# A change to a kernel

A Trainium2 kernel in raw Bass. Each change is traced through the code before it is run; then its result is given, and at the end why.

## The inputs

From the reference program:

~~~python
D_MODEL = 1024
BATCH = 1
SEQ = 1024
DEPTH = 2
GRID_W = 64
CTX_LEN = 256
F32 = jnp.float32
ALPHA = (2.0 * DEPTH) ** 0.25
BETA = (8.0 * DEPTH) ** -0.25
LN_EPS = 1e-5
NORM_EPS = 1e-6
NEG = -1e30
GLA_HEADS = 4
GLA_DK = 64
GLA_DV = 128
GLA_RANK = 16
GLA_TAU = 16.0
GLA_CHUNK = 64
NA_HEADS = 8
NA_DH = 64
NA_KH = 8
NA_KW = 16
ML_HEADS = 4
ML_DQK = 64
ML_DV = 128
ML_CHUNK = 64
SW_HEADS = 8
SW_KV_HEADS = 2
SW_DH = 64
SW_WINDOW = 128
SW_BLOCK = 128
ROPE_BASE = 10000.0
GLA_W = GLA_HEADS * GLA_DV
NA_W = NA_HEADS * NA_DH
ML_W = ML_HEADS * ML_DV
SW_W = SW_HEADS * SW_DH
EVEN_SPLITS = (GLA_HEADS * GLA_DK, GLA_HEADS * GLA_DK, GLA_W, GLA_W, 2 * GLA_RANK, NA_W, NA_W, NA_W, NA_W)
ODD_SPLITS = (ML_HEADS * ML_DQK, ML_HEADS * ML_DQK, ML_W, ML_W, 4 * ML_HEADS, SW_W, SW_KV_HEADS * SW_DH, SW_KV_HEADS * SW_DH, SW_W)
EVEN_IN = sum(EVEN_SPLITS)
ODD_IN = sum(ODD_SPLITS)
EVEN_OUT = GLA_W + NA_W
ODD_OUT = ML_W + SW_W
N_EVEN = (DEPTH + 1) // 2
N_ODD = DEPTH // 2
def setup_inputs(seed: int = 0) -> dict:
    key = jax.random.key(seed)
    ks = jax.random.split(key, 20)
    def nrm(k, shape, scale):
        return jax.random.normal(k, shape, F32) * scale
    ml_base = jnp.stack([jnp.full((ML_HEADS,), -1.0, F32), jnp.linspace(3.0, 6.0, ML_HEADS, dtype=F32)])
    return {
        'x': nrm(ks[0], (BATCH, SEQ, D_MODEL), 1.0),
        'c': nrm(ks[1], (BATCH, D_MODEL), 1.0),
        'ctx': nrm(ks[2], (BATCH, CTX_LEN, D_MODEL), 1.0),
        'c_ctx': nrm(ks[3], (D_MODEL,), 1.0),
        'w_ada': nrm(ks[4], (DEPTH, D_MODEL, 3 * D_MODEL), 0.5 * D_MODEL ** -0.5),
        'b_ada': nrm(ks[5], (DEPTH, 3 * D_MODEL), 0.02),
        'ln_g': 1.0 + nrm(ks[6], (DEPTH, D_MODEL), 0.02),
        'ln_b': nrm(ks[7], (DEPTH, D_MODEL), 0.02),
        'w_in_even': nrm(ks[8], (N_EVEN, D_MODEL, EVEN_IN), D_MODEL ** -0.5),
        'w_out_even': nrm(ks[9], (N_EVEN, EVEN_OUT, D_MODEL), BETA * EVEN_OUT ** -0.5),
        'gla_gate_w': nrm(ks[10], (N_EVEN, 2, GLA_RANK, GLA_HEADS * GLA_DK), GLA_RANK ** -0.5),
        'gla_gate_b': 2.0 + nrm(ks[11], (N_EVEN, 2, GLA_HEADS * GLA_DK), 0.1),
        'gla_norm_g': 1.0 + nrm(ks[12], (N_EVEN, GLA_W), 0.02),
        'na_rpb': nrm(ks[13], (N_EVEN, NA_HEADS, 2 * NA_KH - 1, 2 * NA_KW - 1), 0.1),
        'w_in_odd': nrm(ks[14], (N_ODD, D_MODEL, ODD_IN), D_MODEL ** -0.5),
        'w_out_odd': nrm(ks[15], (N_ODD, ODD_OUT, D_MODEL), BETA * ODD_OUT ** -0.5),
        'ml_gate_b': ml_base[None, None] + nrm(ks[16], (N_ODD, 2, 2, ML_HEADS), 0.1),
        'ml_norm_g': 1.0 + nrm(ks[17], (N_ODD, ML_W), 0.02),
        'sw_sink': nrm(ks[18], (N_ODD, SW_HEADS), 0.5),
    }
def setup_inputs(seed=0):
    import zlib
    import numpy as np
    out = dict(_drawn_inputs(seed))
    spreads = {}
    factors = {'ctx': 3.936,
     'c_ctx': 3.433,
     'b_ada': 6.716,
     'gla_gate_w': 4.282,
     'gla_gate_b': 8.0,
     'gla_norm_g': 38.57,
     'na_rpb': 64.0,
     'ml_norm_g': 60.042,
     'sw_sink': 64.0}
    for name, (base, spread) in spreads.items():
        noise = np.random.default_rng([zlib.crc32(name.encode()), seed]).standard_normal(out[name].shape)
        drawn = base * np.exp(spread * noise) if base else spread * noise
        out[name] = jnp.asarray(drawn.astype(out[name].dtype))
    for name, factor in factors.items():
        out[name] = (out[name] * factor).astype(out[name].dtype)
    return out
~~~

## The kernel

This version passes the check below. Parts that the changes do not touch are left out, as marked.

~~~python
from collections import namedtuple
from contextlib import ExitStack
import numpy as np
import concourse.bass as bass
from concourse import mybir
ALU = mybir.AluOpType
ACT = mybir.ActivationFunctionType
AX_X = mybir.AxisListType.X
F32 = mybir.dt.float32
P = 128
D = 1024
KT = D // P
LAT = 1024
CTX = 256
T = CTX + LAT
# ... lines 16 to 44 left out
VG = 8 * 3 + CT
GATE_ROWS = 64
WBUFS = 5
CHUNKS_ALL = [(0, CTX), (CTX, 512), (CTX + 512, 512)]
# ... lines 49 to 62 left out
TILE_PAIRS = ((("gate", 1, 4), ("gate", 1, 5)), (("sw", 0, "q"), ("sw", 1, "q")), (("gate", 1, 6), ("gate", 1, 7)),
              (("gate", 1, 0), ("gate", 1, 1)), (("sw", 2, "q"), ("sw", 3, "q")), (("gate", 1, 2), ("gate", 1, 3)))
# ... lines 65 to 117 left out
BEHIND = ("rope", "vgather", "gate_sums", "token_parts", "token_last", "tile_sum", "quarter_gated", "quarter_turned")
def interleave(main, filler):
# ... lines 120 to 136 left out
    def both_banks():
        return 0 < done < len(units) and any(x[0] == "pair" and x[3] and x[2] in (6, 4) for x in units[done])
# ... lines 139 to 198 left out
def project(kind, dest, chunks):
    out = []
    for t0, n in chunks:
        bank, stage = Slot(), Slot()
        out += [("mm", kind, dest, t0, n, bank, stage, part) for part in range(4)]
        if dest in ("rq", "kk") and t0 >= CTX:
# ... lines 205 to 209 left out
def values(group, j):
    return project((group, j, "v0"), "vt", [(t0, 2 * P) for t0 in range(0, T, 2 * P)])
# ... lines 212 to 232 left out
    out, at = [], 0
# ... lines 234 to 238 left out
        at = to
# ... lines 240 to 313 left out
    kind = TILE_PAIRS[g][0]
    return kind[0] == "gate" and not early_gate(*kind[1:])
def pair_products(gs, following=None):
    out, behind = [], []
    for n, g in enumerate(gs):
# ... lines 319 to 321 left out
        rows = [[("pair", g, m, part, slot[m], stage.get(m))] for m in PRODUCTS for part in range(2)]
        rows[0] += behind
        name = "quarter_gated" if TILE_PAIRS[g][0][0] == "gate" else "quarter_turned"
        places = {2: 7, 5: 10, 4: 13} if name == "quarter_gated" else {2: 6, 5: 10, 4: 12}
        for m, at in places.items():
# ... lines 327 to 329 left out
        after = gs[n + 1] if n + 1 < len(gs) else following
# ... lines 331 to 344 left out
    out, at, used = [], 0, 0
    for n, e in enumerate(ends):
        out += products[at:e]
        at = e
# ... lines 349 to 355 left out
def cut_after(steps, n):
    at = [i for i, x in enumerate(steps) if x[0] == "pair"][n]
    return steps[:at], steps[at:]
ROW_PARTS = ((0, CTX + 512), (CTX + 512, T))
def make_schedule():
# ... lines 361 to 381 left out
    q, k, v = project(("ml", 0, "q"), "q", CHUNKS_LAT), project(("ml", 0, "k"), "k", CHUNKS_ALL), values("ml", 0)
# ... lines 383 to 387 left out
    q = project(("ml", 1, "q"), "q", CHUNKS_LAT)
# ... lines 389 to 391 left out
    k, v = project(("ml", 1, "k"), "k", CHUNKS_ALL), values("ml", 1)
    vv, kk = project(("sw", 0, "v"), "vv", CHUNKS_ALL), project(("sw", 0, "k"), "kk", CHUNKS_ALL)
    first = k[:4] + v[:8] + k[4:8] + vv[:4] + k[8:] + v[8:] + vv[4:]
    for x in range(4):
        first.insert(12 + 8 * x, ("token_parts", 1, x))
    second = kk + [("tile_sum", 0, x) for x in range(3)]
    early, behind = pair_products((0, 1, 2), 3)
    third = second[-3:] + sum(early, [])
    at = third.index(next(x for x in third if x[0] == "pair" and x[2] == 6))
    third[at:at] = [("token_last", 1, k) for k in range(4)]
# ... lines 402 to 406 left out
    turned = [x[0] for x in three].index("quarter_turned") + 1
# ... lines 408 to 414 left out
        at = last.index(("top", ("att", 1, j, i), unit_of(("att", 1, j, i)), 1)) + 1
# ... lines 416 to 424 left out
    for n, st in enumerate(s):
        if st[0] == "pair":
            last_use[st[4]] = n
    for n, st in enumerate(s):
# ... lines 429 to 443 left out
        at = {"mm": 5, "ada": 3, "ada_turn": 3, "lin_turn": 2, "rows_turn": 2, "gate0": 2, "gate_sums": 2, "gates": 3, "gates_sum": 3, "fast": 5, "pair": 4}.get(st[0])
        if at is not None and st[at] is not None:
            fresh, slot = st[at] not in banks, st[at]
            st[at] = banks.setdefault(st[at], len(banks))
            if fresh:
# ... lines 449 to 453 left out
                if st[0] == "pair":
                    in_use[b] = last_use[slot]
            elif st[0] == "pair":
                BANK_TURN[BANK_OF[st[at]]] = n
        if st[0] in ("mm", "rope"):
            staged = st[2] == "gate" or (st[2] in ("rq", "kk") and st[3] >= CTX)
# ... lines 460 to 462 left out
        if st[0] == "pair" and st[5] is not None:
            st[5] = stages.setdefault(st[5], len(stages))
        if st[0] in ("quarter_gated", "quarter_turned"):
# ... lines 466 to 473 left out
for _s in SCHEDULE:
    for _k in ([("ada", _s[1], _f) for _f in _s[2]] if _s[0] == "ada" else [_s[1]] if _s[0] == "mm" else
               list(TILE_PAIRS[_s[1]]) if _s[0] == "tile_sum" and _s[2] == 0 else
               [("out", _s[1], 2 * _s[3] + (_s[4] == 4), _s[2])] if _s[0] == "fast" and _s[4] in (1, 4) else []):
        if _k not in FIRST and _k != ("lr",) and _k not in PLAN:
            PLAN += [_k, (*_k[:2], "v1")] if _k[2:] == ("v0",) else [_k]
# ... lines 480 to 489 left out
LAST_STAGES = [sorted([s[6] for s in SCHEDULE[:[x[:2] for x in SCHEDULE].index(("fast", l))]
                       if s[0] == "mm" and s[7] == 0 and s[6] is not None]
                      + [s[5] for s in SCHEDULE[:[x[:2] for x in SCHEDULE].index(("fast", l))]
                         if s[0] == "pair" and s[3] == 0 and s[5] is not None])[-2:] for l in range(DEPTH)]
def pair_slot(kind):
    order = [("gla", 0), ("gla", 1), ("na", 0), ("na", 1), ("na", 2), ("na", 3), ("ml", 0), ("ml", 1),
             ("sw", 0), ("sw", 1), ("sw", 2), ("sw", 3)]
    n = order.index(kind[:2])
    return n % 2, (order[n - 2] if n >= 2 else None)
def readers(pair):
    if pair[0] in ("gla", "ml"):
        return [("lin_pe", pair[0] == "ml", pair[1]), ("lin_dve", pair[0] == "ml", pair[1])]
    return [("att_pe", int(pair[0] == "sw"), pair[1])]
def before(uid, n=1):
# ... lines 504 to 527 left out
    def at(self, key):
        name, value = self.known[key] if self.known is not None else ("vector_done", 1)
        return self.sems[name], value
# ... lines 531 to 537 left out
def build(nc, a, known):
    with ExitStack() as stack:
# ... lines 540 to 545 left out
        at, up = c.at, c.up
        hT = sb("hT", [P, KT, T])
        yT = sb("yT", [P, KT, T])
        weights = sb("weights", [P, WBUFS, KT, P])
        pair = sb("pair", [P, 2, 2 * T + VG * P])
# ... lines 551 to 581 left out
        def pq(slot):
            return pair[:, slot, 0:T]
        def pk(slot):
            return pair[:, slot, T:2 * T]
        def pv(slot):
            return pair[:, slot, 2 * T:2 * T + NT * 2 * VW].rearrange("p (t h w) -> p t h w", t=NT, h=2)
        def pg(slot):
            return pair[:, slot, 2 * T:].rearrange("p (c n) -> p c n", n=P)
# ... lines 590 to 593 left out
        def lin_slot(l, p):
            return pair_slot(("ml" if l else "gla", p))[0]
        def att_slot(l, j):
            return pair_slot(("sw" if l else "na", j))[0]
# ... lines 598 to 642 left out
        def lin(at, n=2):
# ... lines 644 to 703 left out
        def raw_tile(l, f):
# ... lines 705 to 708 left out
            return pair[:, slot, o:o + D]
# ... lines 710 to 712 left out
        def token_part(m, k):
# ... lines 714 to 716 left out
            if m == 4 and k == 2:
                ap, k = pair[:, 1, 2 * T + VG * P - HALF:], 0
# ... lines 719 to 723 left out
        def half_at(x):
            return slice(CTX + x * HALF, CTX + (x + 1) * HALF)
        def tile_of(g, x):
            return weights[:, WEIGHT_AT[TILE_PAIRS[g][x]] % WBUFS, :, :]
        def rotated_queries(j):
            return pair[:, 0, 2 * T - CTX:3 * T - CTX] if j == 1 else pq(j % 2)
# ... lines 730 to 732 left out
        def token_sum(l, ps, m):
# ... lines 734 to 739 left out
            elif ps == 0:
                ap = (pair[:, 0, 4 * D:5 * D], pair[:, 1, 4 * D:5 * D], kvT[:, 0:D])[x]
# ... lines 742 to 758 left out
        first_at = ([yT[:, :, :].rearrange("p k t -> p (k t)")[:, x * D:(x + 1) * D] for x in range(8)]
                    + [work[:, x * D:(x + 1) * D] for x in range(4)]
                    + [pair[:, 1, x * D:(x + 1) * D] for x in range(4)])
# ... lines 762 to 784 left out
        def _(sp):
# ... lines 786 to 837 left out
            def gather_values(j):
# ... lines 839 to 847 left out
                sp.dma_start(pg(slot)[:, 24:26, :], a["values"][j, 0:CTX, :].rearrange("(t p) n -> p t n", p=P)).then_inc(
                    *up(f"values_loaded{j % 2}", ("filled", "na", j, "v"), by=16))
# ... lines 850 to 854 left out
            def load_x(k):
                if k < KT:
                    sp.dma_start(hT[:, k, :], a["xT"][k]).then_inc(*up(f"x_loaded{k}", ("x", k), by=16))
# ... lines 858 to 870 left out
            for s in SCHEDULE:
# ... lines 872 to 876 left out
                if s[0] == "mm" and LAST_PRODUCT.get(s[1]) == s:
                    load_weights(WEIGHT_AT[s[1]] + WBUFS + (s[1][2:] == ("v0",)))
                if s[0] == "fast" and s[4] == 1:
                    load_residuals(RESID_AT[(s[1], 2 * s[3] + 1, FAST[s[1]][s[2]][0])] + 3, s[1])
                if s[0] == "pair" and s[2] == 3 and s[3]:
# ... lines 882 to 938 left out
        def _(pe):
# ... lines 940 to 967 left out
            def s_early(k):
                pe.wait_ge(*at(("modulated", k)))
                for n, w in enumerate(("q", "k")):
                    if k == 0:
                        pe.wait_ge(*at(("weight", n)))
                    for t0, m in CHUNKS_ALL:
                        last = nc.tensor.matmul(early_bank(w, t0), weights[:, n, k, :], hT[:, k, t0:t0 + m],
# ... lines 975 to 1019 left out
            def s_mm(kind, dest, t0, n, u, stage, part):
                w = WEIGHT_AT.get(kind)
                src = yT if dest == "out" else hT
                if part == 0:
# ... lines 1024 to 1027 left out
                    if kind[:2] == ("ml", 0):
# ... lines 1029 to 1034 left out
                if dest in ("vt", "vv", "v"):
                    runs = [(x, k) for x in range(n // P) for k in range(KT)]
                    lo, hi = sorted((w % WBUFS, (w + 1) % WBUFS))
                    for x, k in runs[part * len(runs) // 4:(part + 1) * len(runs) // 4]:
                        tokens = hT[:, k, t0 + x * P:t0 + (x + 1) * P]
# ... lines 1040 to 1075 left out
            def s_pair(g, m, part, u, stage):
                one, two = tile_of(g, 0), tile_of(g, 1)
                left = {1: one[:, 0:4], 6: sum_two, 2: one[:, 4:8], 7: two[:, 0:4], 5: sum_one, 4: two[:, 4:8], 3: one[:, 4:8]}[m]
                if part == 0:
# ... lines 1080 to 1084 left out
                    if m == 6:
                        pe.wait_ge(*at(("token_parts", 1, 3)))
# ... lines 1087 to 1091 left out
                    if m == 7:
                        pe.wait_ge(*at(("token_last", 1, 3)))
# ... lines 1094 to 1100 left out
                for k in range(2 * part, 2 * part + 2):
                    if m in (6, 5, 4):
                        right = token_part(m, k)
                    else:
                        right = halves(hT[:, k + (4 if m in (2, 3) else 0), half_at(m in (7, 3))])
                    begins = k == 0 and (m in (1, 6, 7, 5) or (m == 4 and not kept_apart(g)))
                    last = nc.tensor.matmul(to, left[:, k, :], right, start=begins, stop=(k == 3), skip_group_check=True)
                if part:
                    used = {4: 1, 3: 0}.get(m)
                    done(last, ("pair", g, m), *([("weight_used", WEIGHT_AT[TILE_PAIRS[g][used]])] if used is not None else []))
            def s_gates(t0, n, u, stage):
# ... lines 1112 to 1115 left out
                for k in range(KT):
                    rows = slice(32 * (k % 4), 32 * (k % 4) + 32)
                    last = nc.tensor.matmul(PJ[BANK_OF[u]][rows, 0:n], tables[:, GATES_AT + 32 * k:GATES_AT + 32 * (k + 1)],
                                            hT[:, k, t0:t0 + n], start=(k < 4), stop=(k >= 4))
# ... lines 1120 to 1125 left out
            def s_scores(uid, unit):
                _, l, j, i = uid
                if i == 0:
                    for w in (("rq",) if l else ("q", "k")):
                        pe.wait_ge(*at(("filled", "sw" if l else "na", j, w)))
                    if l:
                        pe.wait_ge(*at(("filled", "sw", 0, "kk")))
                        pe.wait_ge(*at(("filled", "sw", 0, "vv")))
# ... lines 1134 to 1174 left out
            def s_pv(uid, unit):
                _, l, j, i = uid
                vals = kvV[:, :, :] if l else pg(att_slot(l, j))
                if l == 0 and i == 0:
                    pe.wait_ge(*at(("filled", "na", j, "v")))
# ... lines 1180 to 1193 left out
            def s_gate0(x, u):
                if x == 0:
                    pe.wait_ge(*at(("filled_lr",)))
                    pe.wait_ge(*at(("loaded", "consts")))
                    for w in ("q", "k"):
                        pe.wait_ge(*at(("filled", "gla", 0, w)))
# ... lines 1200 to 1207 left out
            def s_ml_keys(q):
                p, i = q["p"], q["i"]
                if i == 0:
                    for w in ("q", "k", "v0"):
                        pe.wait_ge(*at(("filled", "ml", p, w)))
# ... lines 1213 to 1269 left out
                        last = nc.tensor.matmul(out_of(1, h, x), buf(q, "at")[:, o:o + P], pv(lin_slot(1, p))[:, t, h, 0:VW],
                                                start=False, stop=True, skip_group_check=True)
# ... lines 1272 to 1306 left out
                            last = nc.tensor.matmul(out_of(l, h, x)[r, :], buf(q, "at")[r, o:o + CHUNK],
                                                    pv(lin_slot(l, p))[r, t, h, 0:P], start=False,
                                                    stop=False, skip_group_check=True)
                done(last, ("inside", l, p, i))
            def s_lin_chunk(q, n):
# ... lines 1312 to 1315 left out
                if n == 0 and i == 0:
                    pe.wait_ge(*at(("filled", "gla", p, "v0")))
# ... lines 1318 to 1364 left out
            part = {"setup": s_setup, "ada": s_ada, "ada_turn": s_ada_turn, "early": s_early,
                    "mm": s_mm, "fast": s_fast, "gates": s_gates, "gates_sum": s_gates_sum, "scores": s_scores,
                    "ptrans": s_ptrans, "pv": s_pv, "gate0": s_gate0, "pair": s_pair,
# ... lines 1368 to 1375 left out
        def _(dve):
            V = nc.vector
            def link(ins, *keys):
                ins.then_inc(*up("vector_done", *keys))
                dve.wait_ge(*c.last("vector_done"))
# ... lines 1381 to 1409 left out
            def s_modulate(k):
                dve.wait_ge(*at(("x", k)))
                for w, (t0, n) in ((1, (0, CTX)), (0, (CTX, LAT))):
                    link(V.tensor_scalar(hT[:, k, t0:t0 + n], hT[:, k, t0:t0 + n], mods[:, 0, 8 + k, w:w + 1],
                                         mods[:, 0, k, w:w + 1], ALU.mult, ALU.add),
                         *([] if w else [("modulated", k)]))
            def s_mm(kind, dest, t0, n, u, stage, part):
# ... lines 1417 to 1419 left out
                if dest == "vt":
# ... lines 1421 to 1424 left out
                    link(V.tensor_copy(value_tiles(kind, t0), two_tiles(u)), ("proj_free", u),
                         *([("filled", *kind)] if t0 + n == T else []))
# ... lines 1427 to 1440 left out
                elif dest == "out":
# ... lines 1442 to 1446 left out
                    link(V.scalar_tensor_tensor(out=hT[:, f, t0:t0 + n], in0=ps, scalar=mods[:, l, 16 + f, w:w + 1],
                                                in1=x_stage[i % 4][:, 0:n], op0=ALU.mult, op1=ALU.add),
                         ("proj_free", u), ("resid_used", i))
                    if f:
                        link(V.tensor_tensor(total(t0, n), hT[:, 0, t0:t0 + n] if f == 1 else total(t0, n),
                                             hT[:, f, t0:t0 + n], ALU.add), ("total", l, f, t0))
            def s_wsum(l, g, x):
# ... lines 1454 to 1457 left out
                elif x == 1:
                    link(V.tensor_tensor(a21, a11, a21, ALU.subtract))
                elif x == 2:
                    link(V.tensor_tensor(a11, a22, a11, ALU.subtract))
                else:
                    link(V.tensor_tensor(a12, a12, a11, ALU.subtract), ("wsum", l, g))
            def s_tsum(l, ps, x):
                t0, n = FAST[l][ps]
                b11, b12, b21, b22 = (yT[:, k:k + 4, t:t + n] for k in (0, 4) for t in (t0, t0 + n))
                t1, t2, t4 = (token_sum(l, ps, m) for m in (5, 6, 4))
                if x == 0:
                    if l == 0:
                        dve.wait_ge(*at(("att_pe", 0, 3)))
                    link(V.tensor_tensor(t1, b12, b11, ALU.subtract))
                elif x == 1:
                    link(V.tensor_tensor(t2, b22, t1, ALU.subtract))
                elif x == 2:
                    link(V.tensor_tensor(b12, b22, b12, ALU.subtract))
                else:
                    link(V.tensor_tensor(t4, b21, t2, ALU.subtract), ("tsum", l, ps))
            def s_fast(l, ps, g, m, u):
# ... lines 1479 to 1491 left out
                def total_of(f):
                    link(V.tensor_tensor(total(t0, 2 * n), hT[:, 0, t0:t0 + 2 * n] if f == 1 else total(t0, 2 * n),
                                         hT[:, f, t0:t0 + 2 * n], ALU.add),
# ... lines 1495 to 1505 left out
                elif m == 7:
# ... lines 1507 to 1509 left out
                    add(hT[:, f2, t0 + n:t0 + 2 * n], u3, f2, 1, res22)
                elif m == 2:
                    add(hT[:, f1, t0:t0 + n], ps_, f1, 0, res11, ("proj_free", u))
                elif m == 3:
                    add(hT[:, f1, t0 + n:t0 + 2 * n], ps_, f1, 1, res12, ("proj_free", u), ("resid_used", r1))
                    if g:
                        total_of(f1)
                elif m == 4:
                    add(hT[:, f2, t0:t0 + n], ps_, f2, 0, res21, ("proj_free", u), ("resid_used", r2))
                    total_of(f2)
            def s_rope(kind, dest, t0, n, u, stage):
                dve.wait_ge(*at(("staged", stage)))
                if kind == ("sw", 0, "k") and t0 == CTX:
                    dve.wait_ge(*at(("tables",)))
                st = vstage[:, stage % 2, 0:n]
                if dest == "kk":
                    dst, key = kvT[:, t0:t0 + n], ("filled", "sw", 0, "kk")
                else:
                    slot, prev = pair_slot(kind)
                    for r in readers(prev) if t0 == CTX else []:
                        dve.wait_ge(*at(r))
                    dst, key = pq(slot)[:, t0:t0 + n], ("filled", "sw", kind[1], "rq")
                lo = t0 - CTX
                link(V.stream_shuffle(dst, st, [(r + 16) % 32 for r in range(32)]))
                link(V.tensor_tensor(dst, dst, tables[:, LAT + lo:LAT + lo + n], ALU.mult))
                link(V.tensor_tensor(st, st, tables[:, lo:lo + n], ALU.mult))
                link(V.tensor_tensor(dst, dst, st, ALU.add), ("stage_used", stage), *([key] if t0 + n == T else []))
            def rotate(kind, t0, n, st, stage, scale):
                dst, lo = rotated_queries(kind[1])[:, t0:t0 + n], t0 - CTX
                link(V.stream_shuffle(dst, st, [(r + 16) % 32 for r in range(32)]))
                link(V.scalar_tensor_tensor(out=dst, in0=dst, scalar=scale, in1=tables[:, LAT + lo:LAT + lo + n],
                                            op0=ALU.mult, op1=ALU.mult))
                link(V.scalar_tensor_tensor(out=st, in0=st, scalar=scale, in1=tables[:, lo:lo + n],
                                            op0=ALU.mult, op1=ALU.mult))
                link(V.tensor_tensor(dst, dst, st, ALU.add), ("stage_used", stage), ("rotated", *kind, t0),
                     *([("filled", "sw", kind[1], "rq")] if (t0 + n == T) != bool(kind[1] % 2) else []))
            def s_pair(g, m, part, u, stage):
                if not part:
                    return
                ps = PJ[BANK_OF[u]][:, 0:HALF]
                if m == 1:
                    return
                dve.wait_ge(*at(("pair", g, m)))
                if m == 6:
                    dve.wait_ge(*at(("first_copied", g)))
                    link(V.tensor_tensor(upper, ps, upper, ALU.add), ("proj_free", u))
                    return
                if m == 7:
                    link(V.tensor_tensor(lower, ps, upper, ALU.add), *([("third_made", g)] if kept_apart(g) else [("proj_free", u)]))
                    return
                tile, half = QUARTER_OF[m]
                kind, t0 = TILE_PAIRS[g][tile], CTX + half * HALF
                other = upper if m == 3 or (m == 4 and kept_apart(g)) else lower
                free = [("quarter", g, m)] + ([("proj_free", u)] if m != 5 else [])
                if kind[0] == "sw":
                    if m != 2:
                        dve.wait_ge(*at(("stage_used", stage - 2)))
                        link(V.tensor_tensor(vstage[:, stage % 2, 0:HALF], ps, other, ALU.add), *free)
                elif not kept_apart(g):
                    y = yT[:, kind[2], half_at(half)]
                    if m == 2:
                        link(V.tensor_copy(y, ps), *free)
                    else:
                        link(V.tensor_tensor(y, ps, other, ALU.add), *free)
                elif m == 2:
                    y = yT[:, kind[2], half_at(half)]
                    dve.wait_ge(*at(("y_turned", kind[1], kind[2])))
                    dve.wait_ge(*at(("exp_read", g, 2)))
# ... lines 1578 to 1583 stand in the diff
                if kind[1] < 2:
                    for r in readers(("ml", 0)):
                        dve.wait_ge(*at(r))
                else:
                    dve.wait_ge(*at(("att_pe", 1, 0)))
                    for r in readers(("ml", 1)):
                        dve.wait_ge(*at(r))
                if m == 2:
                    dve.wait_ge(*at(("staged", stage)))
                rotate(kind, CTX + half * HALF, HALF, vstage[:, stage % 2, 0:HALF], stage, QSCALE)
            def s_quarter_gated(g, m, stage):
                tile, half = QUARTER_OF[m]
                _, l, f = TILE_PAIRS[g][tile]
                if not kept_apart(g):
                    return
                t0 = CTX + half * HALF
                e, y = vstage[:, stage % 2, 0:HALF], yT[:, f, half_at(half)]
                dve.wait_ge(*at(("staged", stage)))
                if m != 2:
                    dve.wait_ge(*at(("y_turned", l, f)))
                    link(V.tensor_tensor(y, y, upper if m == 3 else lower, ALU.mult))
                link(V.tensor_tensor(y, y, e, ALU.mult), ("gated", l, f, t0), ("stage_used", stage), ("gated_quarter", g, m))
            def s_top(uid, unit, hh):
                _, l, j, i = uid
                st = stat[:, number(uid) % 4, :]
                dve.wait_ge(*at(("scores", uid)))
                lo, n = unit_cols(unit)
                if before(uid, 3):
                    dve.wait_ge(*at(("turned", before(uid, 3), turned_by(before(uid, 3), hh))))
                if l == 0 and i == 0:
                    dve.wait_ge(*at(("bias", j, hh)))
                table = (const("band") if l or unit.box is None else
                         tables[:, hh * BIAS:(hh + 1) * BIAS])[:, unit.bias:unit.bias + n]
                least = col("sink_neg", j + 4 * hh) if l else HIGHEST
                link(V.tensor_tensor_reduce(prob(uid, hh)[:, 0:n], score_bank[hh][:, lo:lo + n], table, -1.0,
                                            least, ALU.add, ALU.min, st[:, hh:hh + 1]),
                     ("softmax_max", uid, hh), *([("softmax_dve", uid)] if hh else []))
            def s_recip(uid, unit):
                st = stat[:, number(uid) % 4, :]
                dve.wait_ge(*at(("softmax_act", uid, 1)))
                if uid[1]:
                    link(V.tensor_tensor(st[:, 2:4], st[:, 2:4], st[:, 4:6], ALU.add))
                link(V.reciprocal(st[:, 6:8], st[:, 2:4]), ("recip", uid))
            def s_ptrans(uid, unit, g):
                _, l, j, i = uid
                if g % 2:
                    dve.wait_ge(*at(("turned", uid, g)))
                    if before(uid, 2):
                        dve.wait_ge(*at(("pv", before(uid, 2))))
                    n = len(turn_groups(unit)[g]) * P
                    link(V.tensor_copy(prob_t[i % 2][:, 512 * g:512 * g + n], TP[1][:, 0:n]), ("pt", uid, g))
            def s_pv(uid, unit):
                _, l, j, i = uid
                dve.wait_ge(*at(("pv", uid)))
                if l:
                    dve.wait_ge(*at(("sums_gated", uid)))
                at_col = 2 * len(unit.chunks) * P
# ... lines 1641 to 1645 left out
            def s_gate_sums(x, u):
# ... lines 1647 to 1650 left out
                link(V.scalar_tensor_tensor(out=g, in0=gate_bank(x, u), scalar=0.0,
                                            in1=gate_temp[x % 2][:, 0:n], op0=ALU.min, op1=ALU.subtract), ("g", x),
# ... lines 1653 to 1681 left out
                link(V.tensor_tensor(two(buf(q, "at")), attended(), two(weigh(q)), ALU.mult), ("attend_done", 1, p, i))
# ... lines 1683 to 1694 left out
            def s_lin_mul(q):
# ... lines 1696 to 1708 left out
                if l == 0:
                    if i == 0:
                        for w in ("q", "k"):
                            dve.wait_ge(*at(("filled", "gla", p, w)))
# ... lines 1713 to 1734 left out
                link(V.tensor_tensor(two(buf(q, "at")), of_two(2), by_heads(q, "mask"), ALU.mult), ("attend_done", l, p, i))
# ... lines 1736 to 1796 left out
            def s_rows(part):
# ... lines 1798 to 1810 left out
                link(V.scalar_tensor_tensor(out=R[1][:, lo:hi], in0=R[1][:, lo:hi], scalar=0.0, in1=R[2][:, lo:hi],
                                            op0=ALU.min, op1=ALU.subtract))
# ... lines 1813 to 1832 left out
                link(V.tensor_tensor(R[0], R[0], R[2], ALU.subtract))
                u = rows2[:, 0, :]
                uc = u.rearrange("p (c n) -> p c n", n=P)
                link(V.tensor_tensor(u, R[2], R[3], ALU.subtract))
                m = rowm[:, :].unsqueeze(2).broadcast_to([GATE_ROWS, n, P])
                link(V.tensor_tensor(rows2[:, 1, :].rearrange("p (c n) -> p c n", n=P), uc, m, ALU.add))
                for r, e in ((f, P - 1), (b, 0)):
                    ul = uc[r, :, e:e + 1].broadcast_to([32, n, P])
                    link(V.tensor_tensor(C[6][r, :, :], C[0][r, :, :], ul, ALU.add), *([("rows_dve",)] if e == 0 else []))
            def s_centre(l, ci, f):
                t0, n = NORMS[l][ci]
                if f == 0:
                    dve.wait_ge(*at(("sum", l, t0)))
                    link(V.tensor_scalar(mean_neg[:, 0:n], sum_bank(t0)[:, 0:n], -1.0 / D, None, ALU.mult))
                if tail(l, ci):
                    if f % 2 == 0:
                        h = hT[:, f:f + 2, t0:t0 + n]
                        link(V.tensor_tensor(h, h, mean_neg[:, 0:n].unsqueeze(1).broadcast_to([P, 2, n]), ALU.add),
                             ("centred", l, ci, f), ("centred", l, ci, f + 1))
                    return
                h = hT[:, f, t0:t0 + n]
                link(V.tensor_tensor(h, h, mean_neg[:, 0:n], ALU.add), ("centred", l, ci, f))
                if f >= 2:
                    add_square(l, ci, f - 1)
            def add_square(l, ci, f):
                if tail(l, ci):
                    return
                t0, n = NORMS[l][ci]
                dve.wait_ge(*at(("square", l, ci, f)))
                link(V.tensor_tensor(total(t0, n), total(t0, n), sq_stage[f % 2][:, 0:n], ALU.add),
                     ("square_used", l, ci, f))
            def s_square_sum(l, ci):
                add_square(l, ci, KT - 1)
            def s_scale(l, ci, f):
                t0, n = NORMS[l][ci]
                dve.wait_ge(*at(("rstd", l, ci)))
                if tail(l, ci):
                    if f % 2 == 0:
                        h = hT[:, f:f + 2, t0:t0 + n]
                        link(V.tensor_tensor(h, h, rstd[:, 0:n].unsqueeze(1).broadcast_to([P, 2, n]), ALU.mult),
                             ("scaled", l, ci, f), ("scaled", l, ci, f + 1))
                    for g in range(TAIL_ACT, KT) if f == KT - 1 else ():
                        link(V.tensor_scalar(yT[:, g, t0:t0 + n], hT[:, g, t0:t0 + n], col("ln_g", 8 + g), col("ln_b", 8 + g),
                                             ALU.mult, ALU.add), ("x_after", l, ci, g))
                    return
                h = hT[:, f, t0:t0 + n]
                if l:
                    link(V.scalar_tensor_tensor(out=h, in0=h, scalar=col("ln_g", 8 + f), in1=rstd[:, 0:n], op0=ALU.mult,
                                                op1=ALU.mult), ("scaled", l, ci, f))
                else:
                    link(V.tensor_tensor(yT[:, f, t0:t0 + n], h, rstd[:, 0:n], ALU.mult), ("scaled", l, ci, f))
            def s_blend():
                scale, shift = mods[:, 1, 8:16, :], mods[:, 1, 0:8, :]
                g, b = (col(x, 0, KT).unsqueeze(2).broadcast_to([P, KT, 2]) for x in ("ln_g", "ln_b"))
                link(V.tensor_tensor(blend[:, 0, :, :], scale, g, ALU.mult))
                link(V.tensor_tensor(blend[:, 1, :, :], scale, b, ALU.mult))
                link(V.tensor_tensor(blend[:, 1, :, :], blend[:, 1, :, :], shift, ALU.add), ("blend",))
            def s_next(ci, f):
                t0, n = NORMS[0][ci]
                dve.wait_ge(*at(("h1_made", ci, f)))
                y = yT[:, f, t0:t0 + n]
# ... lines 1894 to 1900 stand in the diff
                    "lin_attend": s_lin_attend, "lin_keys": s_lin_keys, "lin_chunk": s_lin_chunk, "lin_out": s_lin_out, "lin_norm": s_lin_norm, "rows": s_rows,
                    "centre": s_centre, "square_sum": s_square_sum, "scale": s_scale, "blend": s_blend, "next": s_next}
            for s in SCHEDULE:
                if s[0] in part:
                    part[s[0]](*s[1:])
        @block.scalar
        def _(act):
            def link(ins, *keys):
                ins.then_inc(*up("scalar_done", *keys))
                act.wait_ge(*c.last("scalar_done"))
            def run(out, in_, func, keys=(), **kw):
                link(nc.scalar.activation(out, in_, func, **kw), *keys)
            def s_setup():
                nc.scalar.preload_act_table_set("natural_log_exp_and_others")
                act.wait_ge(*at(("loaded", "cols")))
                run(rstat[:, :], col("cond", 0, 16), ACT.Exp, [("cond_exp",)], scale=-1.0)
            def s_gates(t0, n, u, stage):
                act.wait_ge(*at(("proj", u)))
                act.wait_ge(*at(("stage_used", stage - 2)))
                run(vstage[:, stage % 2, 0:n], PJ[BANK_OF[u]][:, 0:n], ACT.Copy, [("staged", stage), ("proj_free", u)])
            def s_gates_sum(t0, n, u, stage):
                act.wait_ge(*at(("proj", u)))
                for ci in norms_of(t0, n):
                    act.wait_ge(*at(("first_spill", ci)))
                for k in range(2):
                    r = slice(k * GATE_ROWS, (k + 1) * GATE_ROWS)
                    run(yT[0:GATE_ROWS, k, t0:t0 + n], PJ[BANK_OF[u]][r, 0:n], ACT.Identity,
                        [("proj_free", u), ("gates_filled", t0 + n)] if k else [],
                        bias=cols[r, COLS["gate_b"][0]:COLS["gate_b"][0] + 1])
            def s_early_copy():
                def copy(w, t0, n, keys=()):
                    run((pq if w == "q" else pk)(0)[:, t0:t0 + n], early_bank(w, t0), ACT.Copy, keys,
                        scale=QSCALE if w == "q" else 1.0)
                act.wait_ge(*at(("early", "q")))
                for t0, n in CHUNKS_LAT:
                    copy("q", t0, n)
                act.wait_ge(*at(("early", "k")))
                copy("q", 0, CTX, [("filled", "gla", 0, "q")])
                for t0, n in CHUNKS_ALL:
                    copy("k", t0, n, [("filled", "gla", 0, "k")] if t0 + n == T else [])
            def s_mm(kind, dest, t0, n, u, stage, part):
                if part != 3:
                    return
                ps = PJ[BANK_OF[u]][:, 0:n]
                if dest == "out":
                    return
                if dest == "vt":
                    return
                act.wait_ge(*at(("proj", u)))
                if stage is not None:
                    if stage >= 2:
                        act.wait_ge(*at(("stage_used", stage - 2)))
                    else:
                        act.wait_ge(*at(("weight_used", "lr")))
                    st = vstage[:, stage % 2, 0:n]
                    if dest == "gate":
                        run(st, ps, ACT.Exp, [("gate_read", stage)], scale=-1.0)
# ... lines 1958 to 1974 left out
                elif dest == "vv":
                    act.wait_ge(*at(("sum", 0, LAST)))
                    run(kvV[:, t0 // P:(t0 + n) // P, :], ps.rearrange("p (t n) -> p t n", n=P), ACT.Copy,
                        [("proj_free", u)] + ([("filled", "sw", 0, "vv")] if t0 + n == T else []))
                elif dest == "kk":
                    act.wait_ge(*at(("lin_pe", False, 1)))
                    run(kvT[:, t0:t0 + n], ps, ACT.Copy, [("proj_free", u)])
                else:
# ... lines 1983 to 1988 left out
                    scaled = dest == ("k" if kind[0] == "ml" else "q")
                    run(dst, ps, ACT.Copy, [("proj_free", u)] + ([("filled", *kind)] if t0 + n == T else []),
                        scale=QSCALE if scaled else 1.0)
            def s_pair(g, m, part, u, stage):
# ... lines 1993 to 1995 left out
                if m == 1:
                    act.wait_ge(*at(("pair", g, 1)))
# ... lines 1998 to 2002 left out
                if kind[0] == "sw" and m != 2:
# ... lines 2004 to 2006 left out
                if kind[0] == "sw":
                    act.wait_ge(*at(("pair", g, 2)))
                    run(e, ps, ACT.Copy, [("staged", stage), ("proj_free", u)])
                    return
                if not kept_apart(g):
                    act.wait_ge(*at(("quarter", g, m)))
                    src = yT[:, kind[2], half_at(QUARTER_OF[m][1])]
                elif m == 2:
                    act.wait_ge(*at(("pair", g, 2)))
# ... lines 2016 to 2126 left out
            def s_centre(l, ci, f):
                t0, n = NORMS[l][ci]
                act.wait_ge(*at(("centred", l, ci, f)))
                if tail(l, ci):
                    if f % 2 == 0:
                        run(tail_squares[:, f:f + 2, 0:n], hT[:, f:f + 2, t0:t0 + n], ACT.Square,
# ... lines 2133 to 2136 left out
                run(sq_stage[f % 2][:, 0:n] if f else total(t0, n), hT[:, f, t0:t0 + n], ACT.Square, [("square", l, ci, f)])
            def s_rstd(l, ci):
                n = NORMS[l][ci][1]
                act.wait_ge(*at(("square_sum", l, ci)))
                run(rstd[:, 0:n], square_bank(ci)[:, 0:n], ACT.Ln, scale=1.0 / D, bias=col("eps", 0))
                run(rstd[:, 0:n], rstd[:, 0:n], ACT.Exp, [("rstd", l, ci)], scale=-0.5)
            def s_scale(l, ci, f):
                t0, n = NORMS[l][ci]
                act.wait_ge(*at(("scaled", l, ci, f)))
                if l == 0:
                    parts = [(1, 0, CTX), (0, CTX, n)] if t0 == 0 else [(0, t0, t0 + n)]
                    for w, lo, hi in parts:
                        run(hT[:, f, lo:hi], yT[:, f, lo:hi], ACT.Identity,
                            ([("h1_made", ci, f)] + ([("h1", ci)] if f == KT - 1 else [])) if w == 0 else [],
                            scale=blend[:, 0, f, w:w + 1], bias=blend[:, 1, f, w:w + 1])
                    return
                if tail(l, ci) and f >= TAIL_ACT:
                    return
                scale = {"scale": col("ln_g", l * 8 + f)} if tail(l, ci) else {}
                run(yT[:, f, t0:t0 + n], hT[:, f, t0:t0 + n], ACT.Identity, [("x_after", l, ci, f)],
                    bias=col("ln_b", l * 8 + f), **scale)
            part = {"setup": s_setup, "early_copy": s_early_copy, "mm": s_mm, "fast": s_fast, "pair": s_pair, "gates": s_gates, "gates_sum": s_gates_sum, "exp": s_exp, "ptrans": s_ptrans,
                    "gate0": s_gate0, "lin_scale": s_lin_scale, "ml_mask": s_ml_mask, "lin_square": s_lin_square, "lin_turn": s_lin_turn,
                    "rows": s_rows, "rows_exp": s_rows_exp, "rows_turn": s_rows_turn,
                    "centre": s_centre, "rstd": s_rstd, "scale": s_scale}
            for s in SCHEDULE:
                if s[0] in part:
                    part[s[0]](*s[1:])
        @block.gpsimd
        def _(pool):
            def s_ptrans(uid, unit, g):
                if uid[1] and g == len(turn_groups(unit)) - 1:
                    _, l, j, i = uid
                    t0 = max(x[0] for x in CHUNKS_LAT if x[0] <= unit.t * P)
                    pool.wait_ge(*at(("pt", uid, g)))
                    pool.wait_ge(*at(("gate_early", 4 + j, t0)))
                    at_col = 2 * len(unit.chunks) * P
                    sums = prob_t[i % 2][:, at_col:at_col + P]
                    pool.tensor_tensor(sums, sums, unit_tokens(yT[:, 4 + j, :], unit), ALU.mult).then_inc(
                        *up("pool_done", ("sums_gated", uid)))
            def s_recip(uid, unit):
                pool.wait_ge(*at(("recip", uid)))
                if before(uid, 2):
                    two_back = before(uid, 2)
                    pool.wait_ge(*at(("turned", two_back, len(turn_groups(unit_of(two_back))) - 1)))
                sums = stat[:, number(uid) % 4, 6:8].unsqueeze(2).broadcast_to([P, 2, DH])
                pool.tensor_copy(sums_wide[uid[3] % 2].rearrange("p (h n) -> p h n", h=2), sums).then_inc(
                    *up("pool_done", ("sums_wide", uid)))
            def linked(ins, *keys):
                ins.then_inc(*up("pool_done", *keys))
                pool.wait_ge(*c.last("pool_done"))
            def s_token_parts(l, k):
                if k == 0:
                    pool.wait_ge(*at(("rows_turned", NT - 2)))
                    pool.wait_ge(*at(("gates_filled", T)))
                    for ci in range(len(NORMS[0])):
                        pool.wait_ge(*at(("h1", ci)))
                b11, b12, b21, b22 = (halves(hT[:, f, half_at(x)]) for f in (k, k + 4) for x in range(2))
# ... lines 2195 to 2205 stand in the diff
                if x == 0:
                    pool.wait_ge(*at(("weight", WEIGHT_AT[TILE_PAIRS[g][1]])))
                    if g:
                        pool.wait_ge(*at(("pair", g - 1, 5)))
                    else:
                        pool.wait_ge(*at(("rows_stored",)))
                    linked(pool.tensor_tensor(sum_one, a21, a22, ALU.add), ("tile_sum", g, 0))
                elif x == 1:
                    pool.wait_ge(*at(("weight", WEIGHT_AT[TILE_PAIRS[g][0]])))
                    linked(pool.tensor_tensor(a21, a11, a21, ALU.subtract), ("tile_sum", g, 1))
                elif x == 2:
                    if g:
                        pool.wait_ge(*at(("pair", g - 1, 6)))
                    linked(pool.tensor_tensor(sum_two, sum_one, a11, ALU.subtract), ("tile_sum", g, 2))
                else:
                    pool.wait_ge(*at(("pair", g, 2)))
                    linked(pool.tensor_tensor(a12, a12, sum_two, ALU.subtract), ("tile_sum", g, 3))
            def s_quarter_gated(g, m, stage):
                tile, half = QUARTER_OF[m]
                f = TILE_PAIRS[g][tile][2]
                if kept_apart(g):
                    return
                e, y = vstage[:, stage % 2, 0:HALF], yT[:, f, half_at(half)]
# ... lines 2229 to 2235 stand in the diff
    return c.new
def constants():
    i = np.arange(P)
    s, t = i[:, None], i[None, :]
    near, far = s % CHUNK <= t[:, 0:CHUNK], s % CHUNK >= t[:, 0:CHUNK]
    parts = {
        "ident": np.eye(P), "ones": np.ones((P, P)),
        "reset": np.broadcast_to(np.arange(512) % CHUNK > 0, (P, 512)) * 1.0,
        "mask": np.concatenate([near, far, near], 1) * 1.0,
        "add": np.where(np.concatenate([s <= t, s >= t, s <= t], 1), 0.0, NEG),
        "band": np.concatenate([np.zeros((P, CTX)), np.where(t >= s, 0.0, NEG), np.zeros((P, P)),
                                np.where(t <= s, 0.0, NEG), np.zeros((P, CTX))], 1),
    }
    out = np.zeros((P, CONST_W), np.float32)
    for name, (o, n) in CONST.items():
        out[:, o:o + n] = parts[name]
    return out
def layer1_tables(w_odd):
    out = np.zeros((P, TABLES_W), np.float32)
    out[:, GATES_AT:GATES_AT + 32 * KT].reshape(P, KT, 32)[:, :, 0:16] = \
        w_odd[:, 1536:1552].reshape(KT, P, 16).transpose(1, 0, 2)
    for g in range(4):
        for r in range(16):
            out[32 * g + r, GATES_SUM_AT + (0, 64, 32, 96)[r // 4] + r % 4] = 1.0
    nf = DH // 4
    freqs = (np.float32(10000.0) ** (-np.arange(nf, dtype=np.float32) / np.float32(nf))).astype(np.float32)
    pos = np.arange(LAT)
    for r in range(P):
        where = (pos // GRID_W if r % DH < DH // 2 else pos % GRID_W).astype(np.float32)
        ang = (where * freqs[r % 16]).astype(np.float32)
        out[r, 0:LAT] = np.cos(ang)
        out[r, LAT:2 * LAT] = -np.sin(ang) if r % 32 < 16 else np.sin(ang)
    return out
def weight_tiles(w):
    we, wo_e, wod, wo_o, wa = w["w_in_even"][0], w["w_out_even"][0], w["w_in_odd"][0], w["w_out_odd"][0], w["w_ada"]
    order = np.concatenate([np.r_[j * DH:(j + 1) * DH, (4 + j) * DH:(5 + j) * DH] for j in range(4)])
    wo_o = np.concatenate([wo_o[:512], wo_o[512:][order]])
    def spread(src, starts, width):
        out = np.zeros((D, P), np.float32)
        for to, fr in starts:
            out[:, to:to + width] = src[:, fr:fr + width]
        return out
    def columns(kind):
        k = kind[0]
        if k == "ada":
            return wa[kind[1]][:, kind[2] * P:(kind[2] + 1) * P]
        if k == "lr":
            return spread(we, [(0, 1536), (16, 1552)], 16)
        if k in ("gla", "ml"):
            src, p = (we if k == "gla" else wod), kind[1]
            o = {"q": p * P, "k": 256 + p * P, "v0": 512 + 256 * p, "v1": 640 + 256 * p}[kind[2]]
            return src[:, o:o + P]
        if k == "na":
            o = {"q": 1568, "k": 2080, "v": 2592}[kind[2]] + kind[1] * P
            return we[:, o:o + P]
        if k == "sw":
            if kind[2] == "q":
# ... lines 2293 to 2365 left out
~~~

## The check

Each version is built for the chip and then run in the instruction-level simulator with its race detector on. The run must end, and the outputs must be finite and agree with the reference within bounds. A version can fail by a data race, a semaphore race, a deadlock, NaN or inf, wrong values, a read of memory that it has not written, or a refusal by the build. The simulator fills memory that was never written with NaN and refuses most reads of bytes that still belong to an earlier tile. The race detector takes semaphore waits and drains, with what follows from them, as order. Queue order serves between TensorE's matmuls and transposes, except in the row-tile case below; on another engine it does not order a compute instruction's write after an earlier compute instruction's read, whatever the distance. It also counts as data races, when nothing orders them, two engines on one PSUM bank and 32-partition quadrant, reads included; two matmuls from different row tiles of one tiling mode into one bank and quadrant; and two Pool instructions in which different Q7 cores both read or both write the same 16 partitions, the cores being counted from each operand's start partition. A wait on an engine's compute instruction covers its earlier compute instructions. Most reads of SBUF or PSUM bytes last written under another tensor's name are refused, padding included.

## Change 1, to the kernel above

~~~diff
--- before.py
+++ after.py
@@ -1578,6 +1578,12 @@
                     link(V.tensor_tensor(y, y, ps, ALU.mult), *free)
                 else:
                     link(V.tensor_tensor(upper if m == 3 else lower, ps, other, ALU.add), *free)
+            def s_token_last(l, k):
+                for kind in (("ml", 1, "q"), ("ml", 1, "k"), ("sw", 0, "kk"), ("ml", 1, "v0"), ("sw", 0, "vv")):
+                    dve.wait_ge(*at(("filled", *kind)))
+                dve.wait_ge(*at(("token_parts", l, k)))
+                b12, b22 = (hT[:, f, half_at(1)] for f in (k, k + 4))
+                link(V.tensor_tensor(b12, b22, b12, ALU.subtract), ("token_last", l, k))
             def s_quarter_turned(g, m, stage):
                 tile, half = QUARTER_OF[m]
                 kind = TILE_PAIRS[g][tile]
@@ -1894,7 +1900,7 @@
                 link(V.tensor_scalar(y, y, col("ln_g", f), col("ln_b", f), ALU.mult, ALU.add), ("x_after", 0, ci, f))
             part = {"setup": s_setup, "ada": s_ada, "ada_turn": s_ada_turn,
                     "modulate": s_modulate, "mm": s_mm, "fast": s_fast, "wsum": s_wsum, "tsum": s_tsum,
-                    "pair": s_pair, "quarter_gated": s_quarter_gated, "quarter_turned": s_quarter_turned,
+                    "pair": s_pair, "token_last": s_token_last, "quarter_gated": s_quarter_gated, "quarter_turned": s_quarter_turned,
                     "rope": s_rope, "top": s_top, "recip": s_recip, "ptrans": s_ptrans, "pv": s_pv,
                     "gate_sums": s_gate_sums, "lin_scale": s_lin_scale, "lin_mul": s_lin_mul, "ml_keys": s_ml_keys,
                     "ml_mask": s_ml_mask, "ml_attend": s_ml_attend, "ml_update": s_ml_update,
@@ -2195,11 +2201,6 @@
                 linked(pool.tensor_tensor(token_part(5, k), b12, b11, ALU.subtract))
                 linked(pool.tensor_tensor(token_part(6, k), b22, token_part(5, k), ALU.subtract))
                 linked(pool.tensor_tensor(token_part(4, k), b21, token_part(6, k), ALU.subtract), ("token_parts", l, k))
-            def s_token_last(l, k):
-                for kind in (("ml", 1, "q"), ("ml", 1, "k"), ("sw", 0, "kk"), ("ml", 1, "v0"), ("sw", 0, "vv")):
-                    pool.wait_ge(*at(("filled", *kind)))
-                b12, b22 = (hT[:, f, half_at(1)] for f in (k, k + 4))
-                linked(pool.tensor_tensor(b12, b22, b12, ALU.subtract), ("token_last", l, k))
             def s_tile_sum(g, x):
                 one, two = tile_of(g, 0), tile_of(g, 1)
                 a11, a12, a21, a22 = one[:, 0:4], one[:, 4:8], two[:, 0:4], two[:, 4:8]
@@ -2229,7 +2230,7 @@
                 pool.wait_ge(*at(("staged", stage)))
                 linked(pool.tensor_tensor(y, y, e, ALU.mult), ("gate_early", f, CTX + half * HALF), ("stage_used", stage))
             part = {"ptrans": s_ptrans, "recip": s_recip, "tile_sum": s_tile_sum, "token_parts": s_token_parts,
-                    "token_last": s_token_last, "quarter_gated": s_quarter_gated}
+                    "quarter_gated": s_quarter_gated}
             for s in SCHEDULE:
                 if s[0] in part:
                     part[s[0]](*s[1:])
~~~

### Trace

1. The hunks in order.
   - Hunk 1 adds a Vector `s_token_last`: five `filled` waits, a new `token_parts` wait, and an in-place subtract on `hT[:, k, half_at(1)]` that increments `vector_done`.
   - Hunk 2 registers it in the Vector `part`.
   - Hunk 3 removes the Pool version, its five waits and its `pool_done` increment.
   - Hunk 4 unregisters it on Pool.

2. Arithmetic and operands. The old and new instructions are both `tensor_tensor(b12, b22, b12, ALU.subtract)`, with `b12 = hT[:, k, half_at(1)]` and `b22 = hT[:, k+4, half_at(1)]`. For k = 0 the planes are 0 and 4; for k = 2, 2 and 6; for k = 3, 3 and 7. All are SBUF, 128 partitions, F32. Two SBUF inputs starting in one quadrant avoid the Vector hang case in the Trainium skill (VectorE). The output equals in1 exactly, and `tensor_tensor` has no 2-port mode there, so no split-half overlap arises. `hT` and `half_at` are defined in the enclosing build.

3. Does the subtract overwrite bytes Pool still reads? `s_token_parts(l, k)` reads `b12` and `b22` for its first two subtracts. Queue order protected the old form partly; across engines it protects nothing. The new line is `dve.wait_ge(*at(("token_parts", l, k)))`. That key sits on the last subtract, which reads `b21`, and each earlier one is `linked`, so it increments `pool_done` and is waited for. For k = 0 only planes 0 and 4 matter to this write; for k = 3, planes 3 and 7. Later token parts touch other planes. Each pair is ordered by its own key.

4. Do earlier matmul readers of `hT` remain ordered? The projections of ml 1 q, k, v0 and sw 0 kk, vv are covered by the same five waits, now on Vector. The gate projection and the layer input were covered by Pool's waits on `gates_filled`, T and every `h1` at k == 0. Those precede the token-parts increments, so the new cross-engine wait carries them over.

5. Do consumers still see the value? `s_pair` with m == 7 waits `("token_last", 1, 3)`, which `at` resolves through the recorded key to a `vector_done` value. The four Vector subtracts use `link`, each waiting on its own increment, so key 3 covers planes 0 to 3. Products m = 1 and m = 6 do not read `b12` through `hT`: m = 1 takes half 0 and m = 6 takes `token_part`. Product 3 reads half 1 of planes k+4, which are only read by the subtract.

6. Can Vector block on itself? Vector makes `("filled","ml",1,"v0")` in `s_mm`, and `("filled","sw",0,"kk")` at the last `s_rope`. Pool could wait for a later Vector step; Vector cannot. `first` holds all of `v`. `kk` comes from `project`, which handles `dest in ("rq","kk")` inside its own `out`, and `second = kk + [tile_sum ...]`. Then `third = second[-3:] + ...` starts with the tile sums, and `token_last` enters it just before the first pair with m == 6. So the kk list, ropes at T included, stands before it. The bodies of `project`, `interleave` and lines 402 to 424 are left out; nothing printed moves a rope past `token_last`.

7. Can Vector and Pool block each other? At `token_last`, Vector waits for `token_parts`, inserted in `first` at 12, 20, 28 and 36, hence earlier on Pool. Pool's preceding `ptrans` and `recip` wait on `pt` and `recip`, both from earlier Vector steps. `rows_turned` must also precede pair 6, because the tensor engine waits there for `("token_parts", 1, 3)`. `tile_sum` (0, 0..2) waits for weights, `rows_stored`, and no later Vector result. The q, k and vv fills are scalar copies of earlier projections. No cycle appears.

8. Which Pool accesses lose protection with the five removed waits? `tile_sum(0, 3)` waits for `("pair", 0, 2)`; later groups wait for pair 5, weights, pair 6 and pair 2. `s_quarter_gated` waits for `staged`; `ptrans` waits for `pt` and `gate_early`; `recip` waits for `recip` and `turned`. None of these writes `hT`, and each printed write names its own producer or reader.

9. Weighing. The riskiest new access is Vector's in-place write of `b12` against Pool's reads, closed by the added `token_parts` wait. The remaining doubt is the unseen placement of the last kk rope relative to `token_last` on Vector, which would be a deadlock if reversed. The printed lists put the rope first. The forecast is a pass.

Verdict before the run: it passes the check (chance of passing: 88 in 100).

### Result

The version passed the check. It also gave the right result on a Trainium2 chip.

## Why change 1 passed

A near version failed with a data race:

~~~text
RaceCondition: Single-core race (core 0)
WRITE(hT) without proper synchronization with prior op READ(hT) which is Pool instruction #46, but this WRITE is only synchronized with Pool instructions through #44.
Prior Instruction I-16670 :  PL TensorTensor wait:S[scalar_done]>=639 out=[dt.float32@yT_set:[[10240, 128], [1280, 2], [1, 256]]] in=[dt.float32@hT_set+768:[[10240, 128], [1, 512]], dt.float32@hT_set+256:[[10240, 128], [1, 512]]] op=AluOpType.subtract  update:S[pool_done]++1
[cut]
~~~

From that version to this one:

~~~diff
--- before.py
+++ after.py
@@ -1582,4 +1582,5 @@
                 for kind in (("ml", 1, "q"), ("ml", 1, "k"), ("sw", 0, "kk"), ("ml", 1, "v0"), ("sw", 0, "vv")):
                     dve.wait_ge(*at(("filled", *kind)))
+                dve.wait_ge(*at(("token_parts", l, k)))
                 b12, b22 = (hT[:, f, half_at(1)] for f in (k, k + 4))
                 link(V.tensor_tensor(b12, b22, b12, ALU.subtract), ("token_last", l, k))
~~~

The subtract overwrites `b12`, half 1 of `hT` planes k, which `s_token_parts` on Pool reads. The rule, from the check's description, is that the order between a write and an earlier read on another engine must come from semaphore waits or drains. The pass rests on `dve.wait_ge(*at(("token_parts", l, k)))`. That key is on the last Pool subtract for k. The subtracts before it are issued through `linked`, which waits on `pool_done` each time, so their reads are complete too.

The near version differs only by lacking this wait. Its message names a WRITE(hT) against Pool instruction #46, with Pool known only through #44. The prior instruction, I-16670, is a Pool subtract reading `hT_set+768` and `hT_set+256`. These are halves 1 and 0 of plane 0, so it is `token_part(5, k)` made from `b12` and `b11` at k = 0. The five `filled` waits follow projections and did not cover that read.

While the subtract ran on Pool, `linked` put it after those reads. Readers stay covered: `s_pair` waits for `("token_last", 1, 3)` at m == 7, and `link` chains the four Vector subtracts.

The trace in hindsight. The forecast was right; step 3 decided it, naming the pair and the closing wait. Step 3 also has a false phrase, "Queue order protected the old form partly": each Pool subtract goes through `linked`, whose `pool.wait_ge` orders the later write fully. Step 7's "both from earlier Vector steps" is a guess for `pt`: Vector's `s_ptrans` makes it only for `g % 2`, and Scalar's body is left out. Step 6 rested on left-out lines of `project`, `interleave` and the final schedule, as it said. The simulator pass settles the doubt in step 9 about the last kk rope: no deadlock. Recounted, the insert positions 12, 20, 28 and 36 and the planes hold.

To carry over. When an in-place write moves to another engine, list every read of those bytes on the engine it leaves, and check that a wait on the new engine covers the last of them; the waits carried over may guard only other readers.
